# Conditioned hybrid transformer with convolution, three attention branches and sixteen-expert routing

A Trainium2 kernel in raw Bass, and a series of changes to it. Each change is traced through the code, then its result is given.

Weights stream from HBM into a six-slot `ring`; the sync engine loads units, and the tensor engine waits on `unit_in` and frees slots through `unit_free`. Two layers with attention, convolution and a mixing stage come first, then three attention branches `a`, `b` and `m`, where an indexer keeps 64 scores per row for branch `a`, and finally a `Fori` loop over 16 experts. The tensor engine writes the PSUM tensors `lin`, `aux` and `sc`; the scalar engine empties `lin`, the vector engine empties `aux` and `sc`, and GpSimd supplies the attention sinks. Counting semaphores order everything: `lin_ready`, `aux_ready` and `scores_ready` rise when a bank has been filled and the matching `_taken` semaphores when it has been read. Inside the expert loop the counters `e_a`, `e_sg`, `e_b`, `e_hid`, `e_out` and `e_acc` are compared with thresholds computed from the loop register `e`.

## The inputs

The reference program's inputs, by name, type and shape:

~~~text
x: float32 [1, 256, 1024]
c: float32 [1, 1024]
ctx: float32 [1, 256, 1024]
c_ctx: float32 [1024]
w_ada: float32 [2, 1024, 3072]
b_ada: float32 [2, 3072]
norm_g: float32 [2, 1024]
w_in: float32 [2, 1024, 2560]
attn_sink: float32 [2, 8]
conv_w: float32 [2, 31, 256]
conv_b: float32 [2, 256]
conv_ln_g: float32 [2, 256]
conv_ln_b: float32 [2, 256]
w_four: float32 [2, 256, 256]
b_four: float32 [2, 256]
w_out: float32 [2, 1024, 1024]
final_g: float32 [1024]
mem_2: float32 [1, 256, 1024]
g_mix_2: float32 [1, 1024]
g_mem_2: float32 [1, 1024]
w_in_2: float32 [1, 1024, 6212]
w_mem_kv_2: float32 [1, 1024, 1024]
w_gate_2: float32 [1, 1024, 3072]
b_gate_2: float32 [1, 3072]
w_branch_2: float32 [1, 3, 512, 1024]
w_out_2: float32 [1, 1024, 1024]
g_ffn_2: float32 [1, 1024]
w_group_2: float32 [1, 1024, 4]
b_group_2: float32 [1, 4]
w_sub_2: float32 [1, 4, 1024, 4]
b_sub_2: float32 [1, 4, 4]
w1_2: float32 [1, 16, 1024, 512]
w3_2: float32 [1, 16, 1024, 512]
w2_2: float32 [1, 16, 512, 1024]
g_final_2: float32 [1024]
~~~

## The kernel

This version passes the check below. Parts that the changes do not touch are left out, as marked.

~~~python
from contextlib import ExitStack
import numpy as np
import concourse.bass as bass
from concourse import mybir
ALU = mybir.AluOpType
ACT = mybir.ActivationFunctionType
AX = mybir.AxisListType
F32 = mybir.dt.float32
P = 128
D = 1024
KT = D // P
SEQ = 256
TT = SEQ // P
DEPTH = 2
HEADS, KVH, HD = 8, 2, 64
CONV_W, CONV_K = 256, 31
PAD = CONV_K // 2
N_EXP, EPG, TOPK = 16, 4, 64
NEG = -1e30
GONE = -3e38
EPS = 1e-6
CB, CA, KK, VV, QQ, FU, GA, GC, GF = 0, 2, 4, 5, 6, 10, 12, 16, 18
IN1 = 20
AQ, AK, AV, IQ, IK, BQ, BK, BV, MQ = 0, 4, 5, 6, 8, 9, 21, 33, 45
IN2 = 49
MK, MV = IN2, IN2 + 4
AT = {AQ + i: i for i in range(5)} | {IQ + i: 5 + i for i in range(3)} | {BQ + i: 8 + i for i in range(24)} \
    | {MQ + i: 32 + i for i in range(4)} | {MK + i: 36 + i for i in range(4)}
ADA = 24
N_HEAD_BLOCKS = DEPTH * (ADA + IN1 + KT) + IN2 + 8 + ADA + 12 + KT
PADDED = N_HEAD_BLOCKS + N_HEAD_BLOCKS % 2
UNIT = 2
SLOTS = 6
EXP_UNITS = 6
N_UNITS = PADDED // UNIT + N_EXP * EXP_UNITS
COL = {}
# ... lines 37 to 44 left out
N_COL = _n
# ... lines 46 to 108 left out
def build(nc, w_stream, x_in, mem_in, cols_in, wfour_in, wsmall_in, c0_in, c1_in, c2_in, out):
    ctx = ExitStack()
    with ctx:
        def sb(name, shape):
            return ctx.enter_context(nc.sbuf_tensor(name, shape, F32))
        def sem(name):
            return ctx.enter_context(nc.semaphore(name))
        ring = sb("ring", [P, SLOTS, UNIT, KT * P])
        X = sb("X", [P, 2, KT, SEQ])
        H = sb("H", [P, 2, KT, SEQ])
        PR = sb("PR", [P, 2 * IN1, SEQ])
        UN = sb("UN", [P, 4352])
        Y = sb("Y", [P, 16, SEQ])
        RS = sb("RS", [P, 512])
        RI = sb("RI", [P, 512])
        MOD = sb("MOD", [P, DEPTH, ADA, 2])
        GS = sb("GS", [P, KT, 2])
        SC = sb("SC", [P, KT, 2])
        cols = sb("cols", [P, N_COL])
        SK = sb("SK", [P, DEPTH * HEADS])
        ST = sb("ST", [P, 4, 4])
        O = sb("O", [P, 4, 512])
        S = sb("S", [P, 2, 772])
        PT = sb("PT", [P, 2, 768])
        SQ = sb("SQ", [P, 2, 512])
        RT = sb("RT", [P, 2, SEQ])
# ... lines 135 to 138 left out
        IW = sb("IW", [P, TT, 8])
        M8 = sb("M8", [P, TT, 8])
        RO = sb("RO", [P, TT, 96])
        CM = sb("CM", [P, TT, N_EXP])
        P1 = PR.rearrange("p (t s) n -> p t s n", s=2)
        YB = Y.rearrange("p (t s) n -> p t s n", s=2)
        U = UN[:, 0:1144].rearrange("p (t s n) -> p t s n", t=2, s=2)
        CV = UN[:, 1144:2168].rearrange("p (t s n) -> p t s n", t=2, s=2)
        FT = UN[:, 2168:3192].rearrange("p (t n) -> p t n", t=4)
        VT = UN[:, 3192:3704].rearrange("p (t n) -> p t n", t=4)
        H1 = H.rearrange("p s k n -> p (s k n)")
        CS = H1[:, 0:2048].rearrange("p (f s n) -> p f s n", f=2, s=2)
        FF = H1[:, 2048:3072].rearrange("p (f s n) -> p f s n", f=2, s=2)
        BVT = UN[:, 0:3072].rearrange("p (t n) -> p t n", t=TT)
        AVT = UN[:, 3072:3328].rearrange("p (t n) -> p t n", t=TT)
        MVT = UN[:, 3328:4352].rearrange("p (t n) -> p t n", t=TT)
        X1 = X[:, 1, :, :].rearrange("p k n -> p (k n)")
        DS = X1[:, 0:512].rearrange("p (t n) -> p t n", t=TT)
        MA = X1[:, 512:1024].rearrange("p (t n) -> p t n", t=TT)
        RL = X1[:, 1024:2048].rearrange("p (h n) -> p h n", h=4)
        E1 = PR.rearrange("p t n -> p (t n)")
        SG = E1[:, 0:512].rearrange("p (b n) -> p b n", b=2)
        HI = E1[:, 512:1536].rearrange("p (k n) -> p k n", k=4)
        CW = E1[:, 1536:1792]
        DG = E1[:, 1792:2048].rearrange("p (t n) -> p t n", t=TT)
        lin = [ctx.enter_context(nc.psum_tensor(f"lin{i}", [P, 512], F32)) for i in range(2)]
        aux = [ctx.enter_context(nc.psum_tensor(f"aux{i}", [P, 512], F32)) for i in range(2)]
        sc = ctx.enter_context(nc.psum_tensor("sc", [P, 2, 1024], F32))
        unit_in = [sem(f"unit_in{i}") for i in range(SLOTS)]
        unit_free = sem("unit_free")
        cols_in_s, x_in_s, consts_in, mem_in_s, c2_in_s, out_s = (
            sem(n) for n in ("cols_in", "x_in", "consts_in", "mem_in", "c2_in", "out_stored"))
        lin_ready, lin_taken = sem("lin_ready"), sem("lin_taken")
        aux_ready, aux_taken = sem("aux_ready"), sem("aux_taken")
        scores_ready, scores_taken = sem("scores_ready"), sem("scores_taken")
        bias_ready, probs_ready, sink_in = (sem(n) for n in ("bias_ready", "probs_ready", "sink_in"))
        silu_c, sinks_ready, pads_ready = sem("silu_c"), sem("sinks_ready"), sem("pads_ready")
        sq_ready, sq_used = sem("sq_ready"), sem("sq_used")
        dve_step = sem("dve_step")
        roped, conv_done, conv_sq, conv_norm, conv_act = (
            sem(n) for n in ("roped", "conv_done", "conv_sq", "conv_norm", "conv_act"))
        idx_mask, merged, gains_ready = sem("idx_mask"), sem("merged"), sem("gains_ready")
        NORMS = ["l0", "l1", "fin1", "mix", "mem", "ffn", "fin2"]
        normed = {n: sem(f"normed_{n}") for n in NORMS}
        shifted = {n: sem(f"shifted_{n}") for n in ("l0", "l1")}
        route_a, route_b = sem("route_logits"), sem("route_exp")
        e_diag, e_cwp, e_cw, e_a, e_b, e_sg, e_hid, e_out, e_acc, e_pe = (
            sem(n) for n in ("e_diag", "e_cw_sum", "e_cw", "e_first", "e_second", "e_silu", "e_hidden",
                             "e_out", "e_added", "e_hidden_used"))
        def col(name, i=0, n=1):
            a = COL[name][0] + i
            return cols[:, a:a + n]
        def t0(name):
            return c0[:, slice(*C0[name])]
        def t1(name):
            return cb[:, slice(*C1[name])]
        def t2(name):
            return cb[:, slice(*C2[name])]
        def item(q, ks, mask, vs, o, scale, sink=None):
            return dict(q=q, ks=ks, mask=mask, vs=vs, o=o, scale=scale, sink=sink, w=sum(k.shape[-1] for k in ks))
# ... lines 199 to 213 left out
        def branch_a():
            return [item(PR[g * HD:g * HD + HD, AT[AQ] + h % 4, t * P:(t + 1) * P],
                         [PR[g * HD:g * HD + HD, AT[AK], 0:P * (t + 1)]], MA[:, t, 0:P * (t + 1)],
                         [AVT[:, j, g * HD:g * HD + HD] for j in range(t + 1)],
                         O[:, t, h * HD:h * HD + HD], HD ** -0.5)
                    for h in range(HEADS) for g in [h // 4] for t in range(TT)]
        def branch_b():
            return [item(PR[0:HD, AT[BQ], 0:P], [PR[r, AT[BK] + 4 * g + h // 2, 0:P * (t + 1)] for g in range(3)],
                         t2(f"dil{t}"),
                         [BVT[:, j, (4 * g + h // 2) * P + r.start:(4 * g + h // 2) * P + r.start + HD]
                          for g in range(3) for j in range(t + 1)],
                         O[:, 2 + t, h * HD:h * HD + HD], HD ** -0.5)
                    | dict(qs=[PR[r, AT[BQ] + 4 * g + h // 2, t * P:(t + 1) * P] for g in range(3)])
                    for h in range(HEADS) for r in [slice(h % 2 * HD, h % 2 * HD + HD)] for t in range(TT)]
        def branch_m():
            return [item(PR[:, AT[MQ] + h, t * P:(t + 1) * P], [PR[:, AT[MK] + h, :]], t2("zero"),
                         [MVT[:, j, h * P:(h + 1) * P] for j in range(TT)], O[:, t, h * P:(h + 1) * P], P ** -0.5)
                    for h in range(4) for t in range(TT)]
        STAGES = {"l0": layer_items(0), "l1": layer_items(1), "a": branch_a(), "b": branch_b(), "m": branch_m()}
# ... lines 233 to 238 left out
        IDX_TURN = first["a"]
        turn = {}
        T_LAST = {}
        V_TURN = {}
        block = ctx.enter_context(nc.Block())
        @block.tensor
        def _(pe):
            mm, tr = nc.tensor.matmul, nc.tensor.transpose
            at = {"lin": 0, "aux": 0, "block": 0, "step": 0, "sq": 0}
            def lin_bank(key=None):
                n = at["lin"]
                if n >= 2:
                    pe.wait_ge(lin_taken, n - 1)
                at["lin"] += 1
                if key is not None:
                    turn[key] = n
                return lin[n % 2]
            def aux_bank(key=None):
                n = at["aux"]
                if n >= 2:
                    pe.wait_ge(aux_taken, n - 1)
                at["aux"] += 1
                if key is not None:
                    turn[key] = n
                return aux[n % 2]
            def block_of_weights():
                b = at["block"]
                at["block"] += 1
                u = b // UNIT
                if b % UNIT == 0:
                    pe.wait_ge(unit_in[u % SLOTS], 16 * (u // SLOTS + 1))
                return ring[:, u % SLOTS, b % UNIT, :].rearrange("p (k m) -> p k m", m=P), b % UNIT == 0 and b > 0
            def product(dst, rhs, wait_k=None):
                w, frees = block_of_weights()
                for k in range(KT):
                    if wait_k:
                        wait_k(k)
                    m = mm(dst, w[:, k, :], rhs(k), start=k == 0, stop=k == KT - 1)
                    if k == 0 and frees:
                        m.then_inc(unit_free, 1)
                return m
            def mean_square(name, ns):
                bank = lin_bank(name)
                for k in range(KT):
                    pe.wait_ge(sq_ready, at["sq"] * KT + k + 1)
                    m = mm(bank[:, 0:ns * SEQ], t0("ones_d"), SQ[:, k % 2, 0:ns * SEQ], start=k == 0, stop=k == KT - 1)
                    m.then_inc(lin_ready if k == KT - 1 else sq_used, 1)
                at["sq"] += 1
            def modulation(layer):
                bank = lin_bank(("ada", layer))
                for t in range(ADA):
                    m = product(bank[:, 2 * t:2 * t + 2], lambda k: SC[:, k, :])
                m.then_inc(lin_ready, 1)
            def rotate(key, src, n_done):
                pe.wait_ge(lin_taken, n_done + 1)
                mm(aux_bank(("rot", key))[:, 0:SEQ], cb[:, 0:P], src, start=True, stop=True).then_inc(aux_ready, 1)
            def turn_tile(key, n_done, v, n):
                pe.wait_ge(lin_taken, n_done + 1)
                bank = aux_bank(("turn", key))
                for j in range(n):
                    m = tr(bank[:, j * P:(j + 1) * P], SQ[:, v % 2, j * P:(j + 1) * P], t0("ident"))
                m.then_inc(aux_ready, 1)
            def attention(name):
                items = STAGES[name]
                for i in range(len(items) + 2):
# ... lines 304 to 313 left out
                    if 1 <= i <= len(items):
                        it, g = items[i - 1], first[name] + i - 1
                        pe.wait_ge(probs_ready, g + 1)
                        nk = it["w"] // P
                        for j in range(nk):
                            if j % 4 == 0:
# ... lines 320 to 324 left out
                    if i >= 2:
                        it, g = items[i - 2], first[name] + i - 2
                        pe.wait_ge(lin_taken, T_LAST[g] + 1)
                        V_TURN[g] = at["aux"]
                        bank = aux_bank()
                        nk = len(it["vs"])
                        for j, v in enumerate(it["vs"]):
                            m = mm(bank[:, 0:v.shape[-1]], PT[:, g % 2, j * P:(j + 1) * P], v, start=j == 0, stop=j == nk - 1)
                        m.then_inc(aux_ready, 1)
            def outputs_turned(name, key, base, ns):
                pe.wait_ge(aux_taken, V_TURN[first[name] + len(STAGES[name]) - 1] + 1)
                for j in range(4):
                    bank = aux_bank((key, j))
                    for t in range(ns * TT):
                        m = tr(bank[:, t * P:(t + 1) * P], O[:, base + t, j * P:(j + 1) * P], t0("ident"))
                    m.then_inc(aux_ready, 1)
            pe.wait_ge(silu_c, 1)
            modulation(0)
            pe.wait_ge(consts_in, 4 * 16)
            for layer in range(DEPTH):
                L = f"l{layer}"
                ns = 2 if layer == 0 else 1
                mean_square(L, 2)
                later, v = None, 0
                for t in range(IN1):
                    both = layer == 0 or t in (KK, VV)
                    n = 512 if both else 256
                    bank = lin_bank((L, t))
                    product(bank[:, 0:n], (lambda k: H[:, 0:2, k, :]) if both else (lambda k: H[:, 0, k, :]),
                            (lambda k: pe.wait_ge(shifted[L], 2 * k + 2)) if t == 0 else None).then_inc(lin_ready, 1)
                    if later:
                        later()
# ... lines 357 to 380 left out
                for f in range(2):
                    pe.wait_ge(aux_taken, turn[L, "dft", ns - 1, f] + 1)
                    bank = aux_bank((L, "mix", f))
                    mm(bank[:, 0:n], t1("bc"), CS[:, f, 0:ns, 0:256], start=True, stop=False)
                    mm(bank[:, 0:n], t1("bs"), CS[:, f, 0:ns, 256:512], start=False, stop=True).then_inc(aux_ready, 1)
                pe.wait_ge(aux_taken, turn[L, "mix", 1] + 1)
                for t in range(2):
# ... lines 388 to 405 left out
            for t in range(IN2):
                bank = lin_bank(("in2", t))
                product(bank[:, 0:SEQ], lambda k: H[:, 0, k, :],
                        (lambda k: pe.wait_ge(normed["mix"], k + 1)) if t == 0 else None).then_inc(lin_ready, 1)
                if later:
                    later()
# ... lines 412 to 415 left out
                elif t < MQ:
                    later = lambda t=t: rotate(("in2", t), PR[:, AT[t], :], turn["in2", t])
                    ropes += 1
                if t == BQ:
                    bank = aux_bank("iw")
                    for tt in range(TT):
                        for k in range(KT):
                            m = mm(bank[:, 4 * tt:4 * tt + 4], H[:, 0, k, tt * P:(tt + 1) * P], wsmall[:, k, 20:24],
                                   start=k == 0, stop=k == KT - 1)
                    m.then_inc(aux_ready, 1)
                if t == BQ + 2:
                    pe.wait_ge(roped, 5 * DEPTH + 8)
                    for tt in range(TT):
                        s, w = IDX_TURN + tt, P * (tt + 1)
                        pe.wait_ge(scores_taken, s - 1)
                        for h in range(4):
                            r = slice(h % 2 * HD, h % 2 * HD + HD)
                            a = h % 2 * 512 + h // 2 * w
                            m = mm(sc[:, s % 2, a:a + w], PR[r, AT[IQ] + h // 2, tt * P:(tt + 1) * P],
                                   PR[r, AT[IK], 0:w], start=True, stop=True, skip_group_check=True)
                        m.then_inc(scores_ready, 1)
            for t in range(MK, MK + 8):
                bank = lin_bank(("in2", t))
                product(bank[:, 0:SEQ], lambda k: H[:, 1, k, :],
                        (lambda k: pe.wait_ge(normed["mem"], k + 1)) if t == MK else None).then_inc(lin_ready, 1)
                if later:
                    later()
                    later = None
# ... lines 444 to 472 left out
            for t in range(KT):
                bank = aux_bank(("out2", t))
                product(bank[:, 0:SEQ], lambda k: H[:, 1, k, :],
                        (lambda k: pe.wait_ge(merged, k + 1)) if t == 0 else None).then_inc(aux_ready, 1)
            mean_square("ffn", 1)
            bank = aux_bank("route")
            for tt in range(TT):
                for k in range(KT):
                    pe.wait_ge(normed["ffn"], k + 1)
                    m = mm(bank[:, 20 * tt:20 * tt + 20], H[:, 0, k, tt * P:(tt + 1) * P], wsmall[:, k, 0:20],
                           start=k == 0, stop=k == KT - 1)
            m.then_inc(aux_ready, 1)
            pe.wait_ge(aux_taken, at["aux"])
            pe.wait_ge(lin_taken, at["lin"])
            base = PADDED // UNIT
            pe.sem_inc(e_cwp, 1)
            with pe.Fori(0, N_EXP) as e:
                def unit(j):
                    u = base + j
                    pe.wait_ge(unit_in[u % SLOTS], 16 * (u // SLOTS + 1) + 16 * e)
                    return ring[:, u % SLOTS, :, :]
                pe.wait_ge(e_diag, e + 1)
                for tt in range(TT):
                    m = mm(sc[:, 0, tt * P:(tt + 1) * P], t0("tri")[:, P:2 * P], DG[:, tt, :], start=True, stop=True,
                           skip_group_check=True)
                m.then_inc(e_cwp, 1)
                for t in range(4):
                    w = unit(t).rearrange("p b (k m) -> p b k m", m=P)
                    pe.wait_ge(e_sg, 4 * e + max(t - 1, 0) + 1)
                    for k in range(KT):
                        m = mm(lin[t % 2][:, 0:SEQ], w[:, 0, k, :], H[:, 0, k, :], start=k == 0, stop=k == KT - 1)
                        if k == 0:
                            m.then_inc(unit_free, 1)
                    m.then_inc(e_a, 1)
                    pe.wait_ge(e_hid, 4 * e + max(t - 1, 0) + 1)
                    for k in range(KT):
                        m = mm(aux[t % 2][:, 0:SEQ], w[:, 1, k, :], H[:, 0, k, :], start=k == 0, stop=k == KT - 1)
                    m.then_inc(e_b, 1)
                pe.wait_ge(e_hid, 4 * e + 5)
                pe.wait_ge(e_acc, 4 * e + 1)
                pe.wait_ge(e_cw, e + 1)
                for j in range(2):
                    w = unit(4 + j).rearrange("p b (i k m) -> p b i k m", m=P, i=2)
                    for b in range(2):
                        mp = 2 * j + b
                        for i in range(2):
                            for k in range(4):
                                m = mm(sc[:, mp // 2, mp % 2 * 512 + i * SEQ:mp % 2 * 512 + (i + 1) * SEQ], w[:, b, i, k, :],
                                       HI[:, k, :], start=k == 0, stop=k == 3, skip_group_check=True)
                                if b == 0 and i == 0 and k == 0:
                                    m.then_inc(unit_free, 1)
                        m.then_inc(e_out, 1)
            bank = lin[0]
            turn["fin2"] = at["lin"]
            at["lin"] += 1
            for k in range(KT):
                pe.wait_ge(sq_ready, at["sq"] * KT + k + 1)
                m = mm(bank[:, 0:SEQ], t0("ones_d"), SQ[:, k % 2, 0:SEQ], start=k == 0, stop=k == KT - 1)
                m.then_inc(lin_ready if k == KT - 1 else sq_used, 1)
        @block.sync
        def _(sp):
            def load(u, slot):
                src = w_stream[u] if isinstance(u, int) else w_stream[bass.ds(u, 1)].rearrange("u p b n -> (u p) b n")
                sp.dma_start(ring[:, slot, :, :], src).then_inc(unit_in[slot], 16)
            rounds = N_UNITS // SLOTS
# ... lines 538 to 550 left out
        def _(act):
            fn = nc.scalar.activation
            at = {"lin": 0, "sq": 0}
            def take():
                n = at["lin"]
                at["lin"] += 1
                act.wait_ge(lin_ready, n + 1)
                return lin[n % 2]
            def squares(name, src, ns, ready):
                for k in range(KT):
                    ready(k)
                    if k >= 2:
                        act.wait_ge(sq_used, (KT - 1) * at["sq"] + k - 1)
                    fn(SQ[:, k % 2, 0:ns * SEQ], src(k), ACT.Square).then_inc(sq_ready, 1)
                at["sq"] += 1
                if name == "mem":
                    act.wait_ge(normed["mix"], 1)
                fn(RS[:, 0:ns * SEQ], take()[:, 0:ns * SEQ], ACT.Sqrt, bias=col("eps")).then_inc(lin_taken, 1)
            def attention(name):
                items = STAGES[name]
                sinks = sum(x["sink"] is not None for n_, its in STAGES.items() for x in its if first[n_] < first[name])
                for i in range(len(items) + 1):
                    if i < len(items):
                        it, g = items[i], first[name] + i
                        act.wait_ge(bias_ready, g + 1)
                        lo = 1
                        if it["sink"] is not None:
                            sinks += 1
                            act.wait_ge(sink_in, sinks)
                            lo = 0
                        p = S[:, g % 2, lo:1 + it["w"]]
                        fn(p, p, ACT.Exp, bias=ST[:, g % 4, 1:2], scale=it["scale"],
                           accum_out=ST[:, g % 4, 2:3]).then_inc(probs_ready, 1)
                    if i >= 1:
                        it, g = items[i - 1], first[name] + i - 1
                        if g >= 2:
                            act.wait_ge(aux_ready, V_TURN[g - 2] + 1)
                        for a in range(0, it["w"], 512):
                            b = min(a + 512, it["w"])
# ... lines 590 to 599 left out
            for layer in range(DEPTH):
                L = f"l{layer}"
                ns = 2 if layer == 0 else 1
                last = (lambda k: None) if layer == 0 else (lambda k: act.wait_ge(aux_taken, turn["l0", "out", k] + 1))
                if layer == 0:
                    act.wait_ge(x_in_s, 16)
# ... lines 606 to 611 left out
                for t in range(IN1):
                    n = 2 if layer == 0 or t in (KK, VV) else 1
                    bank = take()[:, 0:n * SEQ]
                    if t == VV or FU <= t < GA:
                        if v >= 2:
                            act.wait_ge(aux_ready, turn["turn", (L, FU + v - 3 if v > 2 else VV)] + 1)
                        fn(SQ[:, v % 2, 0:n * SEQ], bank, ACT.Copy).then_inc(lin_taken, 1)
                        v += 1
# ... lines 620 to 638 left out
            for t in range(MV + 4):
                bank = take()[:, 0:SEQ]
                if t in turned:
# ... lines 642 to 644 left out
                    v += 1
                else:
                    fn(PR[:, AT[t], :], bank, ACT.Copy).then_inc(lin_taken, 1)
            for name in "abm":
                attention(name)
            for t in range(KT):
                for b in range(3):
                    fn(PR[:, 3 * t + b, :], take()[:, 0:SEQ], ACT.Sigmoid, bias=col("b_gate", b * KT + t)).then_inc(lin_taken, 1)
            squares("ffn", lambda k: X[:, 0, k, :], 1, lambda k: act.wait_ge(aux_taken, turn["out2", k] + 1))
            act.wait_ge(route_a, 1)
            for tt in range(TT):
                r = RO[:, tt, :]
                fn(r[:, 44:48], r[:, 0:4], ACT.Exp, bias=r[:, 24:25], accum_out=r[:, 25:26])
                fn(r[:, 26:27], r[:, 27:28], ACT.Exp, bias=r[:, 28:29]).then_inc(route_b, 1)
            act.sem_inc(e_sg, 1)
            with act.Fori(0, N_EXP) as e:
                for t in range(4):
                    act.wait_ge(e_a, 4 * e + t + 1)
                    act.wait_ge(e_hid, 4 * e + max(t - 1, 0) + 1)
                    fn(SG[:, t % 2, :], lin[t % 2][:, 0:SEQ], ACT.Silu).then_inc(e_sg, 1)
            act.wait_ge(e_acc, 4 * N_EXP + 1)
            for k in range(KT):
                if k >= 2:
                    act.wait_ge(sq_used, (KT - 1) * at["sq"] + k - 1)
                fn(SQ[:, k % 2, 0:SEQ], X[:, 0, k, :], ACT.Square).then_inc(sq_ready, 1)
            act.wait_ge(lin_ready, at["lin"] + 1)
            fn(RS[:, 0:SEQ], lin[0][:, 0:SEQ], ACT.Sqrt, bias=col("eps")).then_inc(lin_taken, 1)
        @block.gpsimd
        def _(pool):
            nc.gpsimd.memset(U[:, :, :, 0:PAD], 0.0)
            nc.gpsimd.memset(U[:, :, :, PAD + SEQ:], 0.0).then_inc(pads_ready, 1)
            pool.wait_ge(sinks_ready, 1)
            n = 0
            for name in ("l0", "l1"):
                for i, it in enumerate(STAGES[name]):
                    g = first[name] + i
                    if g >= 2:
                        pool.wait_ge(probs_ready, g - 1)
                    nc.gpsimd.tensor_copy(S[:, g % 2, 0:1], SK[:, it["sink"]:it["sink"] + 1]).then_inc(sink_in, 1)
        @block.vector
        def _(dve):
            v = nc.vector
            at = {"aux": 0, "step": 0}
            def step(ins):
                at["step"] += 1
                ins.then_inc(dve_step, 1)
                return at["step"]
            def after(n):
                dve.wait_ge(dve_step, n)
            def take(key=None):
                n = at["aux"]
                assert key is None or turn[key] == n, (key, turn[key], n)
                at["aux"] += 1
                dve.wait_ge(aux_ready, n + 1)
                return aux[n % 2]
            def norm(name, src, dst, gain, ns):
                n = ns * SEQ
                dve.wait_ge(lin_taken, turn[name] + 1)
                after(step(v.reciprocal(RI[:, 0:n], RS[:, 0:n])))
                for k in range(KT):
                    for s in range(ns):
                        v.scalar_tensor_tensor(out=dst(k, s), in0=src(k, s), scalar=gain(k, s), in1=RI[:, s * SEQ:(s + 1) * SEQ],
                                               op0=ALU.mult, op1=ALU.mult).then_inc(normed[name], 1)
                dve.wait_ge(normed[name], ns * KT)
            def modulation(layer):
                dve.wait_ge(lin_taken, turn["ada", layer] + 1)
                for s in range(2):
                    n = step(v.tensor_tensor(MOD[:, layer, :, s], MOD[:, layer, :, s], col(f"b_ada{layer}", 0, ADA), ALU.add))
                return n
            def gains(layer, n):
                after(n)
                for s in range(2):
                    n = step(v.scalar_tensor_tensor(out=GS[:, :, s], in0=MOD[:, layer, KT:2 * KT, s], scalar=1.0,
                                                    in1=col(f"norm_g{layer}", 0, KT), op0=ALU.add, op1=ALU.mult))
                after(n)
            ropes = [0]
            def rope(key, x, cos, sin):
                b = ropes[0] % 2
                ropes[0] += 1
                bank = take(("rot", key))
                v.tensor_tensor(RT[:, b, :], bank[:, 0:SEQ], sin, ALU.mult).then_inc(aux_taken, 1)
                n = step(v.tensor_tensor(x, x, cos, ALU.mult))
                after(n)
                v.tensor_tensor(x, x, RT[:, b, :], ALU.add).then_inc(roped, 1)
            def attention(name):
                items = STAGES[name]
                for i in range(len(items) + 2):
                    if i < len(items):
                        it, s, g = items[i], scored_first[name] + i, first[name] + i
                        if g >= 2:
                            dve.wait_ge(lin_ready, T_LAST[g - 2] + 1)
                        dve.wait_ge(scores_ready, s + 1)
                        w, st = it["w"], ST[:, g % 4, :]
                        most = SK[:, it["sink"]:it["sink"] + 1] if it["sink"] is not None else -3e38
                        v.tensor_tensor_reduce(out=S[:, g % 2, 1:1 + w], in0=sc[:, s % 2, 0:w], in1=it["mask"], scale=1.0,
                                               scalar=most, op0=ALU.add, op1=ALU.max, accum_out=st[:, 0:1]).then_inc(scores_taken, 1)
                        dve.wait_ge(scores_taken, s + 1)
                        v.tensor_scalar(st[:, 1:2], st[:, 0:1], -it["scale"], None, ALU.mult).then_inc(bias_ready, 1)
                    if i >= 2:
                        it, g = items[i - 2], first[name] + i - 2
                        st = ST[:, g % 4, :]
                        dve.wait_ge(probs_ready, g + 1)
                        after(step(v.reciprocal(st[:, 3:4], st[:, 2:3])))
                        bank = take()
                        v.tensor_scalar(it["o"], bank[:, 0:it["o"].shape[-1]], st[:, 3:4], None, ALU.mult).then_inc(aux_taken, 1)
            dve.wait_ge(cols_in_s, 16)
            v.tensor_scalar(SK[:, :], col("sink", 0, 16), float(HD) ** 0.5, None, ALU.mult).then_inc(sinks_ready, 1)
            n_mod = modulation(0)
            for layer in range(DEPTH):
                L = f"l{layer}"
                ns = 2 if layer == 0 else 1
                n = ns * SEQ
                gains(layer, n_mod)
                if layer == 0:
# ... lines 759 to 766 left out
                def conv(n_taps):
                    for _ in range(min(n_taps, len(taps))):
# ... lines 769 to 778 left out
                        else:
                            ins.then_inc(conv_done, 1)
                for t in [KK, VV, QQ, QQ + 1, QQ + 2, QQ + 3, FU, FU + 1]:
                    conv(7)
# ... lines 783 to 794 left out
                for t in range(2):
                    ins = v.tensor_tensor(CV[:, t, 0:ns, :], CV[:, t, 0:ns, :], bank[:, 0:n].rearrange("p (s n) -> p s n", s=ns), ALU.subtract)
                ins.then_inc(aux_taken, 1)
                dve.wait_ge(aux_taken, at["aux"])
                for t in range(2):
                    ins = v.tensor_tensor(SQ[:, t, 0:n].rearrange("p (s n) -> p s n", s=ns), CV[:, t, 0:ns, :], CV[:, t, 0:ns, :], ALU.mult)
                ins.then_inc(conv_sq, 1)
                for s in range(ns):
                    for f in range(2):
# ... lines 804 to 806 left out
                for t in range(2):
                    ins = v.tensor_tensor(CV[:, t, 0:ns, :], CV[:, t, 0:ns, :], RI[:, 0:n].rearrange("p (s n) -> p s n", s=ns), ALU.mult)
                ins.then_inc(conv_norm, 1)
                for f in range(2):
                    v.tensor_copy(FF[:, f, 0:ns, :], take((L, "mix", f))[:, 0:n].rearrange("p (s n) -> p s n", s=ns)).then_inc(aux_taken, 1)
# ... lines 812 to 827 left out
                for t in range(KT):
                    bank = take((L, "out", t))
                    for s in range(ns):
                        ins = v.scalar_tensor_tensor(out=X[:, s, t, :], in0=bank[:, s * SEQ:(s + 1) * SEQ],
                                                     scalar=MOD[:, layer, 2 * KT + t, s:s + 1], in1=X[:, s, t, :],
                                                     op0=ALU.mult, op1=ALU.add)
                    ins.then_inc(aux_taken, 1)
            def plain(name, src, dst, gain):
                norm(name, lambda k, s: src[:, k, :], lambda k, s: dst[:, k, :], lambda k, s: col(gain, k), 1)
# ... lines 837 to 842 left out
            for t in range(MV + 4):
# ... lines 844 to 852 left out
                elif t < MQ:
                    dve.wait_ge(lin_taken, turn[key] + 1)
                    rope(key, PR[:, AT[t], :], t2("cos"), t2("sin"))
                if t == BQ - 1:
                    v.tensor_copy(IW[:, :, 0:4], take("iw")[:, 0:8].rearrange("p (t n) -> p t n", t=TT)).then_inc(aux_taken, 1)
                    dve.wait_ge(aux_taken, at["aux"])
                if t == BQ + 1:
                    rounds = []
                    for tt in range(TT):
                        s, w = IDX_TURN + tt, P * (tt + 1)
                        dve.wait_ge(scores_ready, s + 1)
                        n = []
                        for h in range(4):
                            a = h % 2 * 512 + h // 2 * w
                            ins = v.tensor_scalar(RL[:, h, 0:w], sc[:, s % 2, a:a + w], 0.0, IW[:, tt, h:h + 1], ALU.max, ALU.mult)
                            n = step(ins) if h < 3 else None
                        ins.then_inc(scores_taken, 1)
                        dve.wait_ge(scores_taken, s + 1)
                        x = DS[:, tt, 0:w]
                        after(step(v.tensor_tensor(x, RL[:, 0, 0:w], RL[:, 1, 0:w], ALU.add)))
                        after(step(v.tensor_tensor(x, x, RL[:, 2, 0:w], ALU.add)))
                        after(step(v.tensor_tensor(x, x, RL[:, 3, 0:w], ALU.add)))
                        after(step(v.tensor_tensor(x, x, t2(f"causal{tt}"), ALU.add)))
                if BQ + 1 <= t < BQ + 1 + TOPK // 8:
                    for tt in range(TT):
                        x = DS[:, tt, 0:P * (tt + 1)]
                        after(step(v.max(M8[:, tt, :], x)))
                        after(step(v.match_replace(x, M8[:, tt, :], x, GONE)))
                if t == BQ + 1 + TOPK // 8:
                    for tt in range(TT):
                        w = P * (tt + 1)
                        after(step(v.tensor_scalar(MA[:, tt, 0:w], DS[:, tt, 0:w], GONE, NEG, ALU.not_equal, ALU.mult)))
                        ins = v.tensor_tensor(MA[:, tt, 0:w], MA[:, tt, 0:w], t2(f"causal{tt}"), ALU.add)
                        if tt == 0:
                            step(ins)
                    ins.then_inc(idx_mask, 1)
                    dve.wait_ge(idx_mask, 1)
            for b, name in enumerate("abm"):
# ... lines 891 to 893 left out
            for mp in range(4):
# ... lines 895 to 903 left out
                for t in (2 * mp, 2 * mp + 1):
                    v.tensor_tensor(H[:, 1, t, :], PR[:, 3 * t, :], PR[:, 3 * t + 2, :], ALU.add).then_inc(merged, 1)
            for t in range(KT):
                v.tensor_tensor(X[:, 0, t, :], take(("out2", t))[:, 0:SEQ], X[:, 0, t, :], ALU.add).then_inc(aux_taken, 1)
# ... lines 908 to 910 left out
            for tt in range(TT):
                r = RO[:, tt, :]
                ins = v.tensor_tensor(r[:, 0:20], bank[:, 20 * tt:20 * tt + 20], col("b_route", 0, 20), ALU.add)
                if tt == 0:
                    step(ins)
            ins.then_inc(aux_taken, 1)
            dve.wait_ge(aux_taken, at["aux"])
            def link(ins):
                after(step(ins))
            def first_max(out_, x, top, r):
                link(v.tensor_reduce(top, x, AX.X, ALU.max))
                link(v.tensor_scalar(r[:, 80:84], x, top, None, ALU.is_ge))
                link(v.tensor_tensor_scan(r[:, 84:88], r[:, 88:92], r[:, 80:84], 0.0, ALU.mult, ALU.add))
                link(v.scalar_tensor_tensor(out=out_, in0=r[:, 84:88], scalar=1.0, in1=r[:, 80:84], op0=ALU.is_le, op1=ALU.mult))
# ... lines 925 to 940 left out
                dve.wait_ge(route_b, tt + 1)
                link(v.tensor_scalar(r[:, 56:57], r[:, 26:27], 1.0, r[:, 25:26], ALU.add, ALU.mult))
                link(v.reciprocal(r[:, 57:58], r[:, 56:57]))
                link(v.tensor_scalar(r[:, 58:59], r[:, 26:27], r[:, 57:58], None, ALU.mult))
                link(v.tensor_scalar(r[:, 60:64], r[:, 48:52], r[:, 57:58], None, ALU.mult))
                link(v.scalar_tensor_tensor(out=r[:, 60:64], in0=r[:, 52:56], scalar=r[:, 58:59], in1=r[:, 60:64],
                                            op0=ALU.mult, op1=ALU.add))
                for g in range(4):
                    link(v.tensor_scalar(CM[:, tt, 4 * g:4 * g + 4], r[:, 60:64], r[:, 32 + g:33 + g], None, ALU.mult))
            dve.sem_inc(e_hid, 1)
            dve.sem_inc(e_acc, 1)
            with dve.Fori(0, N_EXP) as e:
                dve.wait_ge(e_cwp, e + 1)
                for tt in range(TT):
                    ins = v.tensor_scalar(DG[:, tt, :], t0("ident"), CM[:, tt, bass.ds(e, 1)], None, ALU.mult)
                ins.then_inc(e_diag, 1)
                dve.wait_ge(e_cwp, e + 2)
                v.tensor_copy(CW, sc[:, 0, 0:SEQ]).then_inc(e_cw, 1)
                dve.wait_ge(e_cw, e + 1)
                for t in range(4):
                    dve.wait_ge(e_sg, 4 * e + t + 2)
                    v.tensor_tensor(SG[:, t % 2, :], SG[:, t % 2, :], CW, ALU.mult).then_inc(e_pe, 1)
                    dve.wait_ge(e_b, 4 * e + t + 1)
                    dve.wait_ge(e_pe, 4 * e + t + 1)
                    v.tensor_tensor(HI[:, t, :], aux[t % 2][:, 0:SEQ], SG[:, t % 2, :], ALU.mult).then_inc(e_hid, 1)
                for mp in range(4):
                    dve.wait_ge(e_out, 4 * e + mp + 1)
                    x = X[:, 0, 2 * mp:2 * mp + 2, :].rearrange("p k n -> p (k n)")
                    v.tensor_tensor(x, sc[:, mp // 2, mp % 2 * 512:mp % 2 * 512 + 512], x, ALU.add).then_inc(e_acc, 1)
                dve.wait_ge(e_acc, 4 * e + 5)
            plain("fin2", X[:, 0], H[:, 0], "g_final")
def tiles_of(w, n):
    return w.reshape(KT, P, n, P).transpose(2, 1, 0, 3).reshape(n, P, KT * P)
def pairs_of(w):
    n = w.shape[1] // 256
    return w.reshape(4, P, n, 2, P).transpose(2, 1, 3, 0, 4).reshape(n, P, KT * P)
def per_feature(v):
    return v.reshape(-1, P).T
def kernel(**inputs):
# ... lines 980 to 1005 left out
    def put(name, x):
        cols[:, slice(*COL[name])] = x
# ... lines 1008 to 1032 left out
    for name, x in (("w_stream", w_stream), ("x_in", x_in), ("mem_in", mem_in), ("cols_in", cols), ("wfour_in", wfour),
                    ("wsmall_in", small), ("c0_in", c0), ("c1_in", c1), ("c2_in", c2)):
        arrays[name] = np.ascontiguousarray(x)
        args.append(nc.dram_tensor(name, x.shape, F32, kind="ExternalInput").ap())
    args.append(nc.dram_tensor("out", (P, KT, SEQ), F32, kind="ExternalOutput").ap())
# ... lines 1038 to 1042 left out
~~~

## The check

Each version is built for the chip and then run in the instruction-level simulator with its race detector on. The run must end, and the outputs must be finite and agree with the reference within bounds. A version can fail by a data race (a PSUM bank conflict among them), a semaphore race, a deadlock, NaN or inf, wrong values, a read of memory that it has not written, or a refusal by the build. The simulator fills memory that was never written with NaN and refuses most reads of bytes that still belong to an earlier tile.

## Change 1, to the kernel above

~~~diff
--- before.py
+++ after.py
@@ -504,12 +504,12 @@
                         if k == 0:
                             m.then_inc(unit_free, 1)
                     m.then_inc(e_a, 1)
-                    pe.wait_ge(e_hid, 4 * e + max(t - 1, 0) + 1)
+                    pe.wait_ge(e_hid, 4 * e + max(t - 1, 0))
                     for k in range(KT):
                         m = mm(aux[t % 2][:, 0:SEQ], w[:, 1, k, :], H[:, 0, k, :], start=k == 0, stop=k == KT - 1)
                     m.then_inc(e_b, 1)
-                pe.wait_ge(e_hid, 4 * e + 5)
-                pe.wait_ge(e_acc, 4 * e + 1)
+                pe.wait_ge(e_hid, 4 * e + 4)
+                pe.wait_ge(e_acc, 4 * e)
                 pe.wait_ge(e_cw, e + 1)
                 for j in range(2):
                     w = unit(4 + j).rearrange("p b (i k m) -> p b i k m", m=P, i=2)
@@ -522,6 +522,7 @@
                                 if b == 0 and i == 0 and k == 0:
                                     m.then_inc(unit_free, 1)
                         m.then_inc(e_out, 1)
+            at["sq"] = at["sq"]
             bank = lin[0]
             turn["fin2"] = at["lin"]
             at["lin"] += 1
~~~

The tensor engine's waits on `e_hid` and `e_acc` in the expert loop each drop by one, with the opening `dve.sem_inc` calls kept, and `at["sq"] = at["sq"]` is added. Two things are to be checked: whether all four `HI` tiles are written before the `e_out` matmuls read them, and whether each `aux[t % 2]` bank has been read by the vector engine before the `e_b` matmuls overwrite it.

On the vector engine `dve.sem_inc(e_hid, 1)` stands before the loop, so `e_hid` is 1 plus the number of finished `HI` writes. At expert 0, `pe.wait_ge(e_hid, 4 * e + 4)` asks for 4, which three writes reach. The `e_out` matmuls read `HI[:, k, :]` for k up to 3, so `HI[:, 3, :]` is covered by no wait. That is a fault, but these matmuls stand after the four `e_b` groups, where another one is met first.

In those groups `aux[0]` is written at t = 0, read by the vector engine for `HI[:, 0, :]`, and written again at t = 2. The wait before the second write, `4 * e + max(t - 1, 0)`, is 1 at e = 0. The opening increment alone satisfies it; the read takes `e_hid` from 1 to 2 only when it completes.

The `e_sg` wait at t = 2 asks for 2, which `act.sem_inc(e_sg, 1)` and the first Silu supply, and that Silu reads `lin[0]`. Nothing orders the matmul after the read, and both use one PSUM bank on all 128 partitions.

Verdict: it fails with a data race.

Result: the version failed with a data race.

~~~text
PsumBankConflict: PSUM bank conflict (core 0): PE WRITE(aux0) and the earlier DVE READ(aux0) both use PSUM bank 2, partitions 0-31, and nothing orders them: the earlier instruction is DVE instruction #1039 and engine PE is only synchronized with DVE instructions through #1036. Two engines may not access one 2048-byte PSUM bank within the same 32-partition quadrant at the same time, reads included and whether or not their bytes overlap (here partitions 0-127 on DVE and 0-127 on PE): the bank is one single-ported RAM per partition and the hardware does not arbitrate. On trn2 the NEFF runs to completion and NRT reports TRAINIUM_NC_ERROR_TYPE_PSUM_COLLISION (NRT_EXEC_COMPLETED_WITH_ERR, code 1004), a colliding read can return corrupted data and a colliding Activation or DVE write is mostly dropped; measured for every pairing of a PE write, an Activation read or write and a DVE read or write in one block, clean across quadrants and across banks. Order the two with a semaphore wait, or put them on different banks. (neuron-cc's scheduler fences such pairs, in a pass concourse does not run; Tile serializes the accesses to each PSUM bank.)
[cut]
~~~

## Change 2, to the kernel above

This one passes the check and is taken as given; a later change starts from it.

~~~diff
--- before.py
+++ after.py
@@ -171,7 +171,7 @@
         lin_ready, lin_taken = sem("lin_ready"), sem("lin_taken")
         aux_ready, aux_taken = sem("aux_ready"), sem("aux_taken")
         scores_ready, scores_taken = sem("scores_ready"), sem("scores_taken")
-        bias_ready, probs_ready, sink_in = (sem(n) for n in ("bias_ready", "probs_ready", "sink_in"))
+        bias_ready, probs_ready, sink_in, attn_out = (sem(n) for n in ("bias_ready", "probs_ready", "sink_in", "attn_out"))
         silu_c, sinks_ready, pads_ready = sem("silu_c"), sem("sinks_ready"), sem("pads_ready")
         sq_ready, sq_used = sem("sq_ready"), sem("sq_used")
         dve_step = sem("dve_step")
~~~

## Change 3, on top of change 2

~~~diff
--- before.py
+++ after.py
@@ -332,7 +332,7 @@
                             m = mm(bank[:, 0:v.shape[-1]], PT[:, g % 2, j * P:(j + 1) * P], v, start=j == 0, stop=j == nk - 1)
                         m.then_inc(aux_ready, 1)
             def outputs_turned(name, key, base, ns):
-                pe.wait_ge(aux_taken, V_TURN[first[name] + len(STAGES[name]) - 1] + 1)
+                pe.wait_ge(attn_out, first[name] + len(STAGES[name]))
                 for j in range(4):
                     bank = aux_bank((key, j))
                     for t in range(ns * TT):
@@ -485,7 +485,6 @@
             pe.wait_ge(aux_taken, at["aux"])
             pe.wait_ge(lin_taken, at["lin"])
             base = PADDED // UNIT
-            pe.sem_inc(e_cwp, 1)
             with pe.Fori(0, N_EXP) as e:
                 def unit(j):
                     u = base + j
@@ -498,18 +497,21 @@
                 m.then_inc(e_cwp, 1)
                 for t in range(4):
                     w = unit(t).rearrange("p b (k m) -> p b k m", m=P)
-                    pe.wait_ge(e_sg, 4 * e + max(t - 1, 0) + 1)
+                    if t >= 2:
+                        pe.wait_ge(e_sg, 4 * e + t - 1)
+                    else:
+                        pe.wait_ge(e_sg, 4 * e + t - 1 if False else 4 * e)
                     for k in range(KT):
                         m = mm(lin[t % 2][:, 0:SEQ], w[:, 0, k, :], H[:, 0, k, :], start=k == 0, stop=k == KT - 1)
                         if k == 0:
                             m.then_inc(unit_free, 1)
                     m.then_inc(e_a, 1)
-                    pe.wait_ge(e_hid, 4 * e + max(t - 1, 0) + 1)
+                    pe.wait_ge(e_hid, 4 * e + max(t - 1, 0))
                     for k in range(KT):
                         m = mm(aux[t % 2][:, 0:SEQ], w[:, 1, k, :], H[:, 0, k, :], start=k == 0, stop=k == KT - 1)
                     m.then_inc(e_b, 1)
-                pe.wait_ge(e_hid, 4 * e + 5)
-                pe.wait_ge(e_acc, 4 * e + 1)
+                pe.wait_ge(e_hid, 4 * e + 4)
+                pe.wait_ge(e_acc, 4 * e)
                 pe.wait_ge(e_cw, e + 1)
                 for j in range(2):
                     w = unit(4 + j).rearrange("p b (i k m) -> p b i k m", m=P, i=2)
@@ -522,6 +524,7 @@
                                 if b == 0 and i == 0 and k == 0:
                                     m.then_inc(unit_free, 1)
                         m.then_inc(e_out, 1)
+            at["sq"] = at["sq"]
             bank = lin[0]
             turn["fin2"] = at["lin"]
             at["lin"] += 1
@@ -656,13 +659,12 @@
                 r = RO[:, tt, :]
                 fn(r[:, 44:48], r[:, 0:4], ACT.Exp, bias=r[:, 24:25], accum_out=r[:, 25:26])
                 fn(r[:, 26:27], r[:, 27:28], ACT.Exp, bias=r[:, 28:29]).then_inc(route_b, 1)
-            act.sem_inc(e_sg, 1)
             with act.Fori(0, N_EXP) as e:
                 for t in range(4):
                     act.wait_ge(e_a, 4 * e + t + 1)
-                    act.wait_ge(e_hid, 4 * e + max(t - 1, 0) + 1)
+                    act.wait_ge(e_hid, 4 * e + max(t - 1, 0))
                     fn(SG[:, t % 2, :], lin[t % 2][:, 0:SEQ], ACT.Silu).then_inc(e_sg, 1)
-            act.wait_ge(e_acc, 4 * N_EXP + 1)
+            act.wait_ge(e_acc, 4 * N_EXP)
             for k in range(KT):
                 if k >= 2:
                     act.wait_ge(sq_used, (KT - 1) * at["sq"] + k - 1)
@@ -746,7 +748,9 @@
                         dve.wait_ge(probs_ready, g + 1)
                         after(step(v.reciprocal(st[:, 3:4], st[:, 2:3])))
                         bank = take()
-                        v.tensor_scalar(it["o"], bank[:, 0:it["o"].shape[-1]], st[:, 3:4], None, ALU.mult).then_inc(aux_taken, 1)
+                        v.tensor_scalar(it["o"], bank[:, 0:it["o"].shape[-1]], st[:, 3:4], None, ALU.mult).then_inc(attn_out, 1)
+                        dve.wait_ge(attn_out, g + 1)
+                        v.sem_inc(aux_taken, 1)
             dve.wait_ge(cols_in_s, 16)
             v.tensor_scalar(SK[:, :], col("sink", 0, 16), float(HD) ** 0.5, None, ALU.mult).then_inc(sinks_ready, 1)
             n_mod = modulation(0)
@@ -947,18 +951,16 @@
                                             op0=ALU.mult, op1=ALU.add))
                 for g in range(4):
                     link(v.tensor_scalar(CM[:, tt, 4 * g:4 * g + 4], r[:, 60:64], r[:, 32 + g:33 + g], None, ALU.mult))
-            dve.sem_inc(e_hid, 1)
-            dve.sem_inc(e_acc, 1)
             with dve.Fori(0, N_EXP) as e:
-                dve.wait_ge(e_cwp, e + 1)
+                dve.wait_ge(e_cwp, e)
                 for tt in range(TT):
                     ins = v.tensor_scalar(DG[:, tt, :], t0("ident"), CM[:, tt, bass.ds(e, 1)], None, ALU.mult)
                 ins.then_inc(e_diag, 1)
-                dve.wait_ge(e_cwp, e + 2)
+                dve.wait_ge(e_cwp, e + 1)
                 v.tensor_copy(CW, sc[:, 0, 0:SEQ]).then_inc(e_cw, 1)
                 dve.wait_ge(e_cw, e + 1)
                 for t in range(4):
-                    dve.wait_ge(e_sg, 4 * e + t + 2)
+                    dve.wait_ge(e_sg, 4 * e + t + 1)
                     v.tensor_tensor(SG[:, t % 2, :], SG[:, t % 2, :], CW, ALU.mult).then_inc(e_pe, 1)
                     dve.wait_ge(e_b, 4 * e + t + 1)
                     dve.wait_ge(e_pe, 4 * e + t + 1)
@@ -967,7 +969,7 @@
                     dve.wait_ge(e_out, 4 * e + mp + 1)
                     x = X[:, 0, 2 * mp:2 * mp + 2, :].rearrange("p k n -> p (k n)")
                     v.tensor_tensor(x, sc[:, mp // 2, mp % 2 * 512:mp % 2 * 512 + 512], x, ALU.add).then_inc(e_acc, 1)
-                dve.wait_ge(e_acc, 4 * e + 5)
+                dve.wait_ge(e_acc, 4 * e + 4)
             plain("fin2", X[:, 0], H[:, 0], "g_final")
 def tiles_of(w, n):
     return w.reshape(KT, P, n, P).transpose(2, 1, 0, 3).reshape(n, P, KT * P)
~~~

Attention outputs now signal `attn_out`, followed by a separate `aux_taken` increment, and the expert loop drops its opening `sem_inc` calls and lowers the matching waits by one. Two things are to be checked: whether every lowered wait still orders reuse of `lin`, `aux`, `sc`, `SG`, `HI` and `DG`, and whether `attn_out` and `aux_taken` rise only after `O` is written and the bank read.

Without opening increments the counters hold finished work only. For `lin`, t = 2 and 3 wait for `4 * e + t - 1` Silus, the one two tiles back; t = 0 and 1 wait for `4 * e`, all earlier experts. `aux` and `SG` are reused after `4 * e + max(t - 1, 0)` on `e_hid`: at t = 2 and 3 that is the `HI` write which read the same half. The `e_out` matmuls wait for `4 * e + 4` `HI` writes, `4 * e` adds out of `sc`, and `e_cw`. `DG` is rewritten once `e_cwp` reaches e, and `e_diag` follows the previous expert's `dve.wait_ge(e_acc, 4 * e + 4)`, so `sc` is free. The adds wait on `e_out`, so `HI` is read before the next expert rewrites it.

In `attention` the `tensor_scalar` that reads the bank and writes `it["o"]` raises `attn_out` on completion, once per item. `dve.wait_ge(attn_out, g + 1)` holds `v.sem_inc(aux_taken, 1)` until then, and `aux_taken` still rises once per bank. `outputs_turned` waits for `first[name] + len(STAGES[name])`, which covers every item's `O`.

Verdict: it passes the check.

Result: the version passed the check.

## Change 4, on top of change 3

~~~diff
--- before.py
+++ after.py
@@ -430,8 +430,7 @@
                         pe.wait_ge(scores_taken, s - 1)
                         for h in range(4):
                             r = slice(h % 2 * HD, h % 2 * HD + HD)
-                            a = h % 2 * 512 + h // 2 * w
-                            m = mm(sc[:, s % 2, a:a + w], PR[r, AT[IQ] + h // 2, tt * P:(tt + 1) * P],
+                            m = mm(sc[:, s % 2, h * w:(h + 1) * w], PR[r, AT[IQ] + h // 2, tt * P:(tt + 1) * P],
                                    PR[r, AT[IK], 0:w], start=True, stop=True, skip_group_check=True)
                         m.then_inc(scores_ready, 1)
             for t in range(MK, MK + 8):
@@ -867,8 +866,7 @@
                         dve.wait_ge(scores_ready, s + 1)
                         n = []
                         for h in range(4):
-                            a = h % 2 * 512 + h // 2 * w
-                            ins = v.tensor_scalar(RL[:, h, 0:w], sc[:, s % 2, a:a + w], 0.0, IW[:, tt, h:h + 1], ALU.max, ALU.mult)
+                            ins = v.tensor_scalar(RL[:, h, 0:w], sc[:, s % 2, h * w:(h + 1) * w], 0.0, IW[:, tt, h:h + 1], ALU.max, ALU.mult)
                             n = step(ins) if h < 3 else None
                         ins.then_inc(scores_taken, 1)
                         dve.wait_ge(scores_taken, s + 1)
~~~

The four indexer heads' scores are now packed head after head at `h * w` in `sc`, instead of even and odd heads starting 512 columns apart. Two things are to be checked: whether matmuls whose operands start at partitions 0 and `HD` never write one `sc` bank at the same time, and whether the vector engine reads exactly the columns each head's matmul wrote, each slice within one bank.

`HD` is 64, so `r` puts even heads at partitions 0 to 63 and odd heads at 64 to 127. Consecutive matmuls in `for h in range(4)` thus use different row tiles of the array, with no wait between them. A PSUM bank holds 512 fp32 columns. At tt = 0, w is 128, and the heads land at columns 0, 128, 256 and 384 of `sc[:, s % 2]`, all in its first bank and on all 128 partitions.

The Trainium skill's page "TensorE: Matmul & The Clock Gate" states that matmuls in distinct row groups run concurrently, and its page "PSUM — Partial Sum Buffer" that two such writes into one bank and quadrant collide. Head 1 writes the bank that head 0 can still be writing.

The vector engine reads the same `h * w:(h + 1) * w` slices after `scores_ready`. With w = 128 they end at column 512; with w = 256 two fill each bank and none crosses it. The columns match, but the scores in them come from writes that nothing keeps apart.

Verdict: it fails with a data race.

Result: the version failed with a data race.

~~~text
PsumBankConflict: PSUM bank conflict (core 0): PE WRITE(sc) and the earlier PE WRITE(sc) both use PSUM bank 4, partitions 0-31, and nothing orders them: the earlier instruction is PE instruction #1455 and engine PE is only synchronized with PE instructions through #1444. PSUM collision: two Tensor Engine matmuls from different row tiles (stationary operands at SBUF partitions 0 and 64, tiling mode 64x128) write the same PSUM bank quadrant (partitions 0-127 and 0-127) without ordering. The PE array runs different row tiles of one tiling mode concurrently; on trn2 this is NRT error 1004 (PSUM_COLLISION) at 4 or more fp32 columns per matmul and silently wrong sums at 1-2 columns. Order the two with a semaphore wait, or put them on different banks. (neuron-cc's scheduler fences such pairs, in a pass concourse does not run; Tile serializes the accesses to each PSUM bank.)
[cut]
~~~
